# A change to a kernel

A Trainium2 kernel in Tile. Each change is traced through the code before it is run; then its result is given, and at the end why.

## The inputs

From the reference program:

~~~python
D_MODEL = 2048
BATCH = 1
SEQ = 256
DEPTH = 2
N_A_LAYERS = DEPTH // 2
N_B_LAYERS = DEPTH - N_A_LAYERS
RMS_EPS = 1e-6
ROPE_BASE = 10000.0
RET_HEADS = 8
RET_QK_DIM = D_MODEL // RET_HEADS
RET_V_DIM = 2 * D_MODEL // RET_HEADS
RET_CHUNK = 128
MLA_HEADS = D_MODEL // 128
MLA_NOPE_DIM = 128
MLA_ROPE_DIM = 64
MLA_V_DIM = 128
MLA_KV_RANK = 512
MLA_Q_RANK = 3 * MLA_KV_RANK
ATTN_BLOCK = 128
D_FF = 4 * D_MODEL
kernel_name = "yoco_retention_mla_hybrid"
_drawn_inputs = setup_inputs
def setup_inputs(seed: int = 0) -> dict:
    key = jax.random.key(seed)
    ks = jax.random.split(key, 24)
    f32 = jnp.float32
    out_gain = (2.0 * DEPTH) ** -0.5
    def w(k, shape, fan_in, gain=1.0):
        return jax.random.normal(k, shape, f32) * (gain * fan_in ** -0.5)
    def g(k, shape):
        return 1.0 + 0.02 * jax.random.normal(k, shape, f32)
    nA, nB = N_A_LAYERS, N_B_LAYERS
    ret_in_width = 2 * RET_HEADS * RET_QK_DIM + 2 * RET_HEADS * RET_V_DIM
    x = jax.random.normal(ks[0], (BATCH, SEQ, D_MODEL), f32)
    offset = jax.random.randint(ks[1], (BATCH, 1), 0, 1024, dtype=jnp.int32)
    positions = offset + jnp.arange(SEQ, dtype=jnp.int32)[None, :]
    return {
        "x": x,
        "positions": positions,
        "norm_mix": g(ks[2], (DEPTH, D_MODEL)),
        "norm_mlp": g(ks[3], (DEPTH, D_MODEL)),
        "ret_w_in": w(ks[4], (nA, D_MODEL, ret_in_width), D_MODEL),
        "ret_w_out": w(ks[5], (nA, RET_HEADS * RET_V_DIM, D_MODEL), RET_HEADS * RET_V_DIM, out_gain),
        "kv_norm_in": g(ks[6], (D_MODEL,)),
        "mla_w_kv_down": w(ks[7], (D_MODEL, MLA_KV_RANK + MLA_ROPE_DIM), D_MODEL),
        "mla_kv_norm": g(ks[8], (MLA_KV_RANK,)),
        "mla_w_kv_up": w(ks[9], (MLA_KV_RANK, MLA_HEADS * (MLA_NOPE_DIM + MLA_V_DIM)), MLA_KV_RANK),
        "mla_k_nope_norm": g(ks[10], (MLA_NOPE_DIM,)),
        "mla_k_pe_norm": g(ks[11], (MLA_ROPE_DIM,)),
        "mla_w_dq": w(ks[12], (nB, D_MODEL, MLA_Q_RANK), D_MODEL),
        "mla_q_norm": g(ks[13], (nB, MLA_Q_RANK)),
        "mla_w_uq": w(ks[14], (nB, MLA_Q_RANK, MLA_HEADS * (MLA_NOPE_DIM + MLA_ROPE_DIM)), MLA_Q_RANK),
        "mla_q_nope_norm": g(ks[15], (nB, MLA_NOPE_DIM)),
        "mla_q_pe_norm": g(ks[16], (nB, MLA_ROPE_DIM)),
        "mla_w_o": w(ks[17], (nB, MLA_HEADS * MLA_V_DIM, D_MODEL), MLA_HEADS * MLA_V_DIM, out_gain),
        "mlp_w1": w(ks[18], (DEPTH, D_MODEL, D_FF), D_MODEL),
        "mlp_w2": w(ks[19], (DEPTH, D_FF, D_MODEL), D_FF, out_gain),
    }
def setup_inputs(seed=0):
    import zlib
    import numpy as np
    out = dict(_drawn_inputs(seed))
    spreads = {}
    factors = {'norm_mix': 4.4,
     'norm_mlp': 3.551,
     'kv_norm_in': 8.0,
     'mla_kv_norm': 8.0,
     'mla_k_nope_norm': 8.0,
     'mla_k_pe_norm': 8.0,
     'mla_q_norm': 8.0,
     'mla_q_nope_norm': 8.0,
     'mla_q_pe_norm': 8.0}
    for name, (base, spread) in spreads.items():
        noise = np.random.default_rng([zlib.crc32(name.encode()), seed]).standard_normal(out[name].shape)
        drawn = base * np.exp(spread * noise) if base else spread * noise
        out[name] = jnp.asarray(drawn.astype(out[name].dtype))
    for name, factor in factors.items():
        out[name] = (out[name] * factor).astype(out[name].dtype)
    return out
~~~

## The kernel

This version passes the check below. Parts that the changes do not touch are left out, as marked.

~~~python
import itertools
import math
from contextlib import ExitStack
import numpy as np
import concourse.bass as bass
import concourse.tile as tile
from concourse import mybir
from concourse._compat import with_exitstack
F32 = mybir.dt.float32
F32R = mybir.dt.float32r
BF16 = mybir.dt.bfloat16
I32 = mybir.dt.int32
AF = mybir.ActivationFunctionType
ALU = mybir.AluOpType
AX = mybir.AxisListType
PSUM = bass.MemoryType.PSUM
P = 128
NT = 2
class Pairs:
    def __init__(self, tiles, sums, kinds):
        self.tiles, self.sums, self.kinds = tiles, sums, kinds
    def __len__(self):
        n = 0
        while n < len(self.tiles) and (n not in self.kinds or self.sums[n] is not None):
            n += 1
        return n
    def __getitem__(self, i):
        return self.tiles[i], self.sums[i]
S = NT * P
D = 2048
KD = D // P
NB = 4
EPS = 1e-6
RH, RDK, RDV = 8, 256, 512
NOPE, ROPE, MV, KVR, QR = 128, 64, 128, 512, 1536
KV_NBS, Q_NB = (320, 256), 384
GROUPS = (4, 4, 4, 4)
THREE, FOUR, HEAD = (3, 5, 7), (1, 3, 5, 7), (2, 4, 6, 7)
PI = math.pi
G_MIX0, G_MLP0, G_KV, G_MIX1, G_MLP1 = 0, 16, 32, 48, 64
G_CKV, G_CQ, G_KN, G_QN, G_ALL = 80, 84, 96, 97, 98
C_INVR, C_INVM, C_MASK, C_ID, C_ALL = 0, 128, 160, 544, 672
MAGIC = 1.5 * 2.0**23
MAGIC_HI = 1.5 * 2.0**35
def _pi_parts():
    two_pi = 2 * PI
    c1 = round(two_pi * 2**9) / 2**9
    c2 = round((two_pi - c1) * 2**23) / 2**23
    return c1, c2, two_pi - c1 - c2
@with_exitstack
def yoco(ctx: ExitStack, tc: tile.TileContext, a):
    nc = tc.nc
    pool = ctx.enter_context(tc.tile_pool(name="sb", bufs=1))
    psum = ctx.enter_context(tc.tile_pool(name="ps", bufs=1, space=PSUM))
    def f2k(shape, name, dtype=F32):
        return pool.tile([P, *shape], dtype, tag="f2k", bufs=14, name=name)
    def small(w, name):
        return pool.tile([P, w], F32, tag="small", bufs=36, name=name)
    def shaped(t, shape):
        v = t[:, : math.prod(shape)]
        return v.rearrange("p (a b) -> p a b", a=shape[0]) if len(shape) == 2 else v
    def bank(tag, shape, name):
        t = psum.tile([P, 512], F32, tag=tag, bufs=4 if tag == "acc" else 2, name=name)
        return shaped(t, shape)
    def two_banks(name):
        return psum.tile([P, 2, 512], F32, tag="at", bufs=1, name=name)
    def act_tile(name, dtype=F32R):
        return pool.tile([P, 2, 2, S], dtype, tag="act", bufs=24, name=name)
    queue = []
    clock, count = [0], itertools.count()
    def later(n, fn):
        queue.append((clock[0] + n, next(count), fn))
    def run_first():
        i = min(range(len(queue)), key=lambda i: queue[i][:2])
        due, _, fn = queue.pop(i)
        fn()
    def tick():
        clock[0] += 1
        while queue and min(q[0] for q in queue) <= clock[0]:
            run_first()
    def need(items, n):
        while len(items) < n:
            run_first()
    gains = pool.tile([P, G_ALL], F32, name="gains")
    cst = pool.tile([P, C_ALL], F32, name="cst")
    pos_i = pool.tile([P, NT], I32, name="pos_i")
    gpe = pool.tile([P, 2 * ROPE], F32, name="gpe")
# ... lines 88 to 90 left out
    neg_half = pool.tile([P, 16], F32, name="neg_half")
# ... lines 92 to 94 left out
    dram = ctx.enter_context(tc.tile_pool(name="dr", bufs=1, space=bass.MemoryType.DRAM))
    x_home = [[dram.tile([P, 512], F32, name=f"xh_{t}_{b}") for b in range(NB)] for t in range(NT)]
    x = [[None] * NB for t in range(NT)]
    def x_tiles(name):
        def bring(b):
            both = act_tile(f"x_{name}{b}", F32)
            for t in range(NT):
                x[t][b] = both[:, t].rearrange("p i s -> p (i s)")
                nc.gpsimd.dma_start(x[t][b], x_home[t][b])
        for b in range(NB):
            later(2 * b, lambda b=b: bring(b))
    def to_home(c, p):
        for j in range(2):
            for t in range(NT):
                for part in c[t][j]:
                    nc.gpsimd.dma_start(x_home[t][2 * p + j], part, accum_op=ALU.add)
    def into_x(done, c, p):
        for j in range(2):
            later(2 * j, lambda j=j: done(2 * p + j, [c[t][j] for t in range(NT)]))
    def gain(col):
        return gains[:, col : col + 1]
    def rstd(total, n, w, name):
        m = small(w, f"{name}_m")
        nc.gpsimd.tensor_scalar(m, total, 1.0 / n, EPS, op0=ALU.mult, op1=ALU.add)
        r = small(w, f"{name}_r")
        nc.gpsimd.tensor_tensor(r, m, neg_half[:, :w], op=ALU.pow)
        return r
    def rstds(total, sizes, name):
        w = total.free_size()
        m, r = small(w, f"{name}_m"), small(w, f"{name}_r")
        view = m.rearrange("p (t i h) -> p t i h", t=NT, i=len(sizes))
        for i, n in enumerate(sizes):
            nc.vector.tensor_scalar(view[:, :, i], total[:, :, i], 1.0 / n, EPS, op0=ALU.mult, op1=ALU.add)
        nc.gpsimd.tensor_tensor(r, m, neg_half[:, :w], op=ALU.pow)
        return r.rearrange("p (t i h) -> p t i h", t=NT, i=len(sizes))
    def square_sum(src, acc, name):
        junk = pool.tile([P, 512], BF16, tag="junk", bufs=1, name=f"{name}_sq")
        nc.scalar.activation(junk[:, : src.free_size()], src, AF.Square, accum_out=acc)
    def split(h, l, src, scale=None):
        if scale is None:
            nc.scalar.copy(h, src)
            nc.vector.tensor_tensor(l, src, h.bitcast(F32), op=ALU.subtract)
        else:
            nc.scalar.activation(h, src, AF.Copy, scale=scale)
            nc.vector.scalar_tensor_tensor(
                l, src, scale, h.bitcast(F32), op0=ALU.mult, op1=ALU.subtract
            )
    def split_act(v, src, scales=(None, None)):
        if scales == (None, None):
            split(v[:, :, 0], v[:, :, 1], src)
        else:
            for j in range(2):
                split(v[:, j, 0], v[:, j, 1], src[:, j], scales[j])
    def transposed(srcs, name):
        tp = bank("tp", [2, S], name)
        for j in range(2):
            for t in range(NT):
                nc.tensor.transpose(tp[:, j, t * P : (t + 1) * P], srcs(t, j), ident)
        return tp
    def stream(w, chunk, cols, name, use, done=None, before=None):
        raw = pool.tile([P, 2048], F32, tag="raw", bufs=4, name=f"{name}_raw")
# ... lines 156 to 158 left out
        for half in range(2):
            wh = pool.tile([P, 1024], F32R, tag="wh", bufs=5, name=f"{name}_wh{half}")
            wl = pool.tile([P, 1024], F32R, tag="wl", bufs=5, name=f"{name}_wl{half}")
# ... lines 162 to 177 left out
        tick()
    def piece(w, chunk, acc, act, g, nk, nb, name, before=None, done=None):
        if before is None:
            need(act, 2 * g + 2)
        def use(half, wh, wl):
            for j in range(2):
                k = g * 4 + half * 2 + j
                rh, rl = (v[:, j * nb : (j + 1) * nb] for v in (wh, wl))
                for t in range(NT):
                    ah, al = (act[k // 2][:, j, i, t * P : (t + 1) * P] for i in range(2))
                    nc.tensor.matmul(acc[t], ah, rh, start=k == 0, stop=False)
                    nc.tensor.matmul(acc[t], ah, rl, start=False, stop=False)
                    nc.tensor.matmul(acc[t], al, rh, start=False, stop=k == nk - 1)
        stream(
            w, chunk, 4 * nb, f"{name}{g}", use, done and (lambda: done(acc)),
            before and (lambda half: before(2 * g + half)),
        )
    def gemm_t(w, chunk0, act, nk, name, done):
        acc = accs(512, name)
        n = nk // 8
# ... lines 198 to 205 left out
                        def low():
                            nc.tensor.matmul(acc[f][:, 0:S], wl[:, cols], a[:, 0], start=False, stop=False)
# ... lines 208 to 215 left out
    def quad(w, chunk, x, mm, name):
        raw = pool.tile([P, 2048], F32, tag="raw", bufs=4, name=f"{name}_raw")
        nc.sync.dma_start(raw, w[chunk])
        v, more = x
        def a(t, k):
            return [v[:, k, i, t * P : (t + 1) * P] for i in range(2)]
        def s(n):
            return [more[:, n // 2, i, n % 2 * P : (n % 2 + 1) * P] for i in range(2)]
        b = raw.rearrange("p (i n) -> p i n", i=4)
        def parts(src, part):
            n = src.free_size() // 512
            wh, wl = (
                pool.tile([P, 2, 512], F32R, tag=f"w{i}", bufs=5, name=f"{name}_w{i}{part}")[:, :n] for i in "hl"
            )
            split(wh, wl, src)
            return [[i[:, j] for i in (wh, wl)] for j in range(n)]
# ... lines 232 to 257 left out
        mm("c21", a(1, 1), u4)
    def gemm_pair(w, chunk0, act, kinds, name, done):
        made = {}
        total, count = {}, {}
        for seven in kinds:
            for key in ("c11", "c12", "c21"):
                total[key] = total.get(key, 0) + (1 if seven else 2)
            for key in ("p1", "p5", "p6", "p7") if seven else ("c22", "c22"):
                total[key] = total.get(key, 0) + 1
        def get(key):
            if key not in made:
                if key in ("p6", "p7"):
                    both = two_banks(f"{name}_p67")
                    made["p6"], made["p7"] = both[:, 0], both[:, 1]
                else:
                    made[key] = bank("tp" if key[0] == "p" else "acc", [512], f"{name}_{key}")
            return made[key]
        def mm(key, lhs, rhs):
            dst, n = get(key), count.get(key, 0)
            count[key] = n + 1
            (ah, al), (bh, bl) = lhs, rhs
            nc.tensor.matmul(dst, ah, bh, start=n == 0, stop=False)
            nc.tensor.matmul(dst, ah, bl, start=False, stop=False)
            nc.tensor.matmul(dst, al, bh, start=False, stop=n == total[key] - 1)
        for i in range(len(kinds)):
            need(act, i + 1)
            v, more = act[i]
            quad(w, chunk0 + i, (v, more if kinds[i] else None), mm, f"{name}{i}")
            if i == len(kinds) - 1:
                queue.append((clock[0] + 1, -1, lambda: pair_out(made, name, done)))
            tick()
    def pair_out(c, name, done):
        o = {}
        for key in ("c22", "c12", "c11", "c21", "p1", "p5"):
            o[key] = f2k([512], f"{name}_{key}")
            nc.scalar.copy(o[key], c[key])
        v, u = (f2k([512], f"{name}_{i}") for i in "vu")
        nc.vector.tensor_tensor(v, c["p6"], o["p1"], op=ALU.add)
        nc.vector.tensor_tensor(u, c["p7"], v, op=ALU.add)
        def rest():
            nc.vector.tensor_tensor(v, o["p5"], v, op=ALU.subtract)
            nc.vector.tensor_tensor(o["p5"], o["p5"], u, op=ALU.subtract)
            done([[(o["c11"], o["p1"]), (o["c12"], v)], [(o["c21"], u), (o["c22"], o["p5"])]])
        later(1, rest)
    def summed(c):
        for row in c:
            for block in row:
                nc.vector.tensor_tensor(block[0], block[0], block[1], op=ALU.add)
        return [[block[0] for block in row] for row in c]
    def with_sums(blocks, name):
        blocks = blocks.rearrange("p j (t n) -> p (j t) n", t=NT)
        sums = f2k([4, P], f"{name}_sum")
        nc.vector.tensor_tensor(sums[:, 0:2], blocks[:, 0:2], blocks[:, 1:4:2], op=ALU.subtract)
        nc.vector.tensor_tensor(sums[:, 2], sums[:, 1], blocks[:, 0], op=ALU.subtract)
        nc.vector.tensor_tensor(sums[:, 3], blocks[:, 2], sums[:, 2], op=ALU.add)
        more = act_tile(f"{name}_more")
        split_act(more, sums.rearrange("p (j t) n -> p j (t n)", j=2))
        return more
    def accs(nb, name):
        return [bank("acc", [nb], f"{name}_acc{t}") for t in range(NT)]
    def gemm(w, chunk0, act, nk, nb, name, done, before=None):
        acc = accs(nb, name)
        n = nk // 4
        for g in range(n - 1):
            piece(w, chunk0 + g, acc, act, g, nk, nb, name, before)
        last_piece(w, chunk0, acc, act, nk, nb, name, done, before)
    def last_piece(w, chunk0, acc, act, nk, nb, name, done, before=None):
        g = nk // 4 - 1
        piece(w, chunk0 + g, acc, act, g, nk, nb, name, before, done)
    def gemm_blocks(w, chunk_of, act, nk, name, done):
        n = nk // 4
        first = [accs(512, f"{name}{b}") for b in range(2)]
        for b in range(2):
            for g in range(n - 1):
                piece(w, chunk_of(b) + g, first[b], act, g, nk, 512, f"{name}{b}")
        for b in range(2):
            last_piece(w, chunk_of(b), first[b], act, nk, 512, f"{name}{b}", lambda acc, b=b: done(b, acc))
        for b in range(2, NB):
            gemm(w, chunk_of(b), act, nk, 512, f"{name}{b}", lambda acc, b=b: done(b, acc))
    def x_block_t(blocks, b, g0s, outs, name, sums):
        for k2 in range(2):
            tp = transposed(
                lambda t, j: blocks[t][:, (2 * k2 + j) * P : (2 * k2 + j + 1) * P], f"{name}_tp{b}{k2}"
            )
            for g0, out in zip(g0s, outs):
                scales = [gain(g0 + b * 4 + k2 * 2 + j) for j in range(2)]
                v = act_tile(f"{name}{g0}_{b}{k2}")
                if not sums:
                    split_act(v, tp, scales)
                    out.append(v)
                elif 2 * b + k2 in FOUR:
                    u = f2k([2, S], f"{name}u_{b}{k2}")
                    for j in range(2):
                        nc.scalar.activation(u[:, j], tp[:, j], AF.Copy, scale=scales[j])
                    split_act(v, u)
                    out.append((v, with_sums(u, f"{name}{b}{k2}")))
                else:
                    split_act(v, tp, scales)
                    out.append((v, None))
    def x_rstd(ss, name):
        r = []
        for t in range(NT):
            tot = small(1, f"{name}_tot{t}")
            nc.vector.reduce_sum(tot, ss[t], axis=AX.X)
            r.append(rstd(tot, D, 1, f"{name}{t}"))
        return r
    def add_to_x(acc, b, ss, name):
        for t in range(NT):
            for part in acc[t] if isinstance(acc[t], tuple) else (acc[t],):
                nc.vector.tensor_tensor(x[t][b], part, x[t][b], op=ALU.add)
            if ss is not None:
                square_sum(x[t][b], ss[t][:, b : b + 1], f"{name}_{t}{b}")
    def into_next(ss, g0s, outs, r, name, sums=False):
        def done(b, acc):
            add_to_x(acc, b, ss, name)
            blocks = [x[t][b] for t in range(NT)]
            for t in range(NT):
                nc.gpsimd.dma_start(x_home[t][b], blocks[t])
            later(1, lambda: x_block_t(blocks, b, g0s, outs, name, sums))
            if b == NB - 1:
                r.extend(x_rstd(ss, name))
        return done
    c1, c2, c3 = _pi_parts()
    pos_f = pool.tile([P, NT], F32, name="pos_f")
    def sincos(inv, w, name, pos_f=pos_f):
        n = NT * w
        def f2k(shape, name):
            return shaped(act_tile(name, F32).rearrange("p j i s -> p (j i s)"), shape)
# ... lines 386 to 390 left out
        for i in range(2):
            nc.gpsimd.tensor_scalar(k[:, i], flat, 1 / (2 * PI), 0.25 * i, op0=ALU.mult, op1=ALU.add)
        nc.gpsimd.tensor_scalar(k, k, MAGIC, -MAGIC, op0=ALU.add, op1=ALU.add)
        kh = f2k([2, n], f"{name}_kh")
        nc.gpsimd.tensor_scalar(kh, k, MAGIC_HI, -MAGIC_HI, op0=ALU.add, op1=ALU.add)
        kl = f2k([2, n], f"{name}_kl")
        nc.gpsimd.tensor_tensor(kl, k, kh, op=ALU.subtract)
        r = f2k([2, n], f"{name}_rr")
        both = flat.unsqueeze(1).to_broadcast([P, 2, n])
        part = f2k([2, n], f"{name}_part")
        def less(dst, src, kk, c):
            nc.gpsimd.tensor_scalar(part, kk, c, None, op0=ALU.mult)
            nc.gpsimd.tensor_tensor(dst, src, part, op=ALU.subtract)
        less(r, both, kh, c1)
        for kk, c in ((kl, c1), (kh, c2), (kl, c2), (k, c3)):
            less(r, r, kk, c)
        nc.gpsimd.tensor_scalar(r[:, 1], r[:, 1], PI / 2, None, op0=ALU.add)
        nc.gpsimd.tensor_scalar(k, r, 1 / (2 * PI), MAGIC, op0=ALU.mult, op1=ALU.add)
        nc.gpsimd.tensor_scalar(k, k, -MAGIC, None, op0=ALU.add)
        for c in (c1, c2 + c3):
            less(r, r, k, c)
        lim = 3.1415925
        nc.gpsimd.tensor_scalar(r, r, lim, -lim, op0=ALU.min, op1=ALU.max)
        def finish(zero):
            sc = f2k([2, n], f"{name}_sc")
            nc.scalar.activation(sc, r, AF.Sin, bias=zero)
            return sc.rearrange("p i (t w) -> p i t w", t=NT)
        return finish
    scale = (NOPE + ROPE) ** -0.5
    rope_tab = pool.tile([P, 2, S], F32, name="rope_tab")
    pe_tabs = [[pool.tile([P, 2, ROPE], F32, name=f"petab{t}{i}") for i in range(2)] for t in range(NT)]
    gqn = pool.tile([P, 1], F32, name="gqn")
# ... lines 423 to 437 left out
    def ret_tables():
        nc.vector.tensor_copy(pos_f, pos_i)
        ret_sc.append(sincos(cst[:, C_INVR : C_INVR + 128], 128, "tr"))
    def scale_tables():
        r0.extend(x_rstd(ss0, "n0"))
        zero = small(1, "no_turn")
        nc.gpsimd.tensor_scalar(zero, r0[1], 0.0, None, op0=ALU.mult)
        no_turn.append(zero)
        sc = ret_sc[0](zero)
        scaled = f2k([2, NT, P], "tr_scaled")
        for t in range(NT):
            nc.vector.tensor_scalar(scaled[:, :, t], sc[:, :, t], r0[t], None, op0=ALU.mult)
        def turn():
            nc.scalar.copy(rope_tab, transposed(lambda t, j: scaled[:, j, t], "tr_tp"))
        later(2, turn)
    act0, sums0, r0, ret_sc, mla_sc, no_turn = [], [], [], [], [], []
    def first_inputs(c):
# ... lines 455 to 460 left out
        if c in HEAD:
            def again():
                t = f2k([2, S], f"x0s_{c}")
                nc.sync.dma_start(t, a["xt"][:, 2 * c : 2 * c + 2, :])
                def sum_up():
                    for j in range(2):
                        nc.scalar.activation(t[:, j], t[:, j], AF.Copy, scale=gain(G_MIX0 + 2 * c + j))
                    sums0[c] = with_sums(t, f"a0s_{c}")
                later(2, sum_up)
            later({2: 21, 4: 15, 6: 17, 7: 19}[c], again)
    ss0 = [small(NB, f"ss0_{t}") for t in range(NT)]
    def x_in(t, b):
        return a["x"][t * P : (t + 1) * P, b * 512 : (b + 1) * 512]
    def load_x(b):
        for t in range(NT):
            x0 = f2k([512], f"x0_{t}{b}")
            nc.sync.dma_start(x0, x_in(t, b))
            square_sum(x0, ss0[t][:, b : b + 1], f"n0_{t}{b}")
            nc.gpsimd.dma_start(x_home[t][b], x0)
    def start(half):
        first_inputs(half)
        if half == 3:
            nc.sync.dma_start(pos_i, a["pos"])
            nc.sync.dma_start(cst, a["cst"])
            nc.sync.dma_start(gpe, a["gpe"])
        if half == 5:
            ret_tables()
        if half == 7:
            for b in range(NB):
                later(2 + b, lambda b=b: load_x(b))
            later(6, scale_tables)
    def ret_rope(acc, out, name, wait):
        u = f2k([2, S], f"{name}_u")
        for i in range(2):
            nc.scalar.copy(u[:, i], acc[i][:, S:])
            nc.vector.tensor_tensor(u[:, i], acc[i][:, 0:S], u[:, i], op=ALU.add)
        def rotate():
            q = f2k([2, S], f"{name}_q")
            v = f2k([2, S], f"{name}_v")
            cos = rope_tab[:, 1].unsqueeze(1).to_broadcast([P, 2, S])
            nc.vector.tensor_tensor(q, u, cos, op=ALU.mult)
            for i in range(2):
                nc.vector.tensor_tensor(v[:, i], u[:, 1 - i], rope_tab[:, 0], op=ALU.mult)
            nc.vector.tensor_tensor(q[:, 0], q[:, 0], v[:, 0], op=ALU.subtract)
            nc.vector.tensor_tensor(q[:, 1], q[:, 1], v[:, 1], op=ALU.add)
            out.append(q)
        later(wait, rotate)
    def ret_scores(h, qk, out):
        dec = f2k([S], f"dec{h}")
# ... lines 510 to 525 left out
    def ret_out(h, s, v, gate, y_act):
        o = two_banks(f"o{h}")
        ys = []
        for t in range(NT):
            for m in range(t + 1):
                lo = m * S + (t - m) * P
                sh, sl = (i[:, lo : lo + P] for i in s)
                vh, vl = v[m]
                nc.tensor.matmul(o[:, t], sh, vh, start=m == 0, stop=False)
                nc.tensor.matmul(o[:, t], sh, vl, start=False, stop=False)
                nc.tensor.matmul(o[:, t], sl, vh, start=False, stop=m == t)
        for t in range(NT):
            so = small(1, f"so{h}{t}")
# ... lines 539 to 543 left out
        if h == 0:
            no_move, pos = small(1, "no_move"), small(NT, "pos_m")
            nc.gpsimd.tensor_scalar(no_move, ro, 0.0, None, op0=ALU.mult)
            nc.gpsimd.tensor_scalar(pos, pos_f, no_move, None, op0=ALU.add)
            mla_sc.append(sincos(cst[:, C_INVM : C_INVM + 32], 32, "tm", pos))
            later(25, mla_tables)
        def turn():
            for k2 in range(2):
                tp = transposed(lambda t, j: ys[t][:, (2 * k2 + j) * P : (2 * k2 + j + 1) * P], f"ytp{h}{k2}")
                yt = act_tile(f"y{h}{k2}")
                more = None
                if len(y_act) in (HEAD if h < RH // 2 else THREE[1:]):
                    u = f2k([2, S], f"yu{h}{k2}")
                    nc.scalar.copy(u, tp)
                    split_act(yt, u)
                    more = with_sums(u, f"y{h}{k2}")
                else:
                    split_act(yt, tp)
                y_act.append((yt, more))
        later(2, turn)
    ss = [small(NB, f"ss1_{t}") for t in range(NT)]
    act, r = [], []
    into_n1 = into_next(ss, [G_MLP0], [act], r, "n1", True)
    halves = [[], []]
    def ret_projected(h, qk, gate, v, s):
        wait = 0 if h else 8
        def keyed(acc):
            ret_rope(acc, qk, f"rk{h}", max(wait - 4, 0))
            later(max(wait - 4, 0) + (2 if h else 1), ret_scores(h, qk, s))
        gemm_t(a["ret_w_qk"], h * 2, act0, KD, f"rq{h}", lambda acc: ret_rope(acc, qk, f"rq{h}", max(wait - 2, 0)))
        gemm_t(a["ret_w_qk"], (RH + h) * 2, act0, KD, f"rk{h}", keyed)
    def ret_valued(src, h, s, v, gate):
        for t in range(NT):
            vh = f2k([512], f"vh{h}{t}", F32R)
            vl = f2k([512], f"vl{h}{t}", F32R)
            split(vh, vl, src[t], r0[t])
            v.append((vh, vl))
        later(1, lambda: ret_out(h, s, v, gate, halves[h // 4]))
    def ret_out_half(i):
        w = a["ret_w_out"]
        if i:
            x_tiles("ro")
        for p in range(2):
            kinds = THREE[1:] if i else HEAD
            def done(c, p=p):
                into_x(into_n1, c, p) if i else to_home(c, p)
            gemm_pair(w, p * 16 + 8 * i, halves[i], [k in kinds for k in range(8)], f"ro{i}{p}", done)
    for h in range(RH):
        qk, gate, v, s = [], [], [], []
        if h == 0:
            def gated(acc, gate=gate):
                src = [f2k([512], f"gate_raw{t}") for t in range(NT)]
                for t in range(NT):
                    nc.scalar.copy(src[t], acc[t])
                def silu():
                    for t in range(NT):
                        g = f2k([512], f"gate0{t}")
                        nc.scalar.activation(g, src[t], AF.Silu, scale=r0[t])
                        gate.append(g)
                later(8, silu)
            gemm(a["ret_w_gv0"], 0, act0, KD, 512, "rg0", gated, start)
            ret_projected(h, qk, gate, v, s)
# ... lines 606 to 610 left out
        def paired(c, h=h, gate=gate, v=v, s=s):
            c = summed(c)
            for t in range(NT):
                nc.scalar.activation(c[t][0], c[t][0], AF.Silu, scale=r0[t])
                gate.append(c[t][0])
            ret_valued([c[t][1] for t in range(NT)], h, s, v, gate)
# ... lines 617 to 619 left out
        need(r0, NT)
        kinds = HEAD if h > 1 else HEAD[1:]
        gemm_pair(
            a["ret_w_gv"], (h - 1) * 8, Pairs(act0, sums0, kinds), [k in kinds for k in range(8)], f"rp{h}", paired
        )
    ret_out_half(1)
    def mlp(layer, act, r, done):
        w1, w2 = a[f"mlp_w1_{layer}"], a[f"mlp_w2_{layer}"]
        f0 = 0
        for gi, nf in enumerate(GROUPS):
            hid, blocks = [], []
            last = gi == len(GROUPS) - 1
            def up(c, p, hid=hid, blocks=blocks, last=last):
                need(r, NT)
                c = summed(c)
                for t in range(NT):
                    for i in range(2):
                        nc.scalar.activation(c[t][i], c[t][i], AF.Relu, scale=r[t])
                def turn(i):
                    for q in (2 * i, 2 * i + 1):
                        name = f"hid{layer}_{p}{q}"
                        tp = transposed(
                            lambda t, j: c[t][q // 2][:, (q % 2 * 2 + j) * P : (q % 2 * 2 + j + 1) * P], f"{name}_tp"
                        )
                        u = f2k([2, S], f"{name}_u")
                        nc.scalar.activation(u, tp, AF.Square)
                        v = act_tile(name)
                        split_act(v, u)
                        blocks.append((v, with_sums(u, name) if len(blocks) in (THREE if last else FOUR) else None))
                        hid.append(v)
                later(0, lambda: turn(0))
                later(1, lambda: turn(1))
            for p in range(f0 // 2, (f0 + nf) // 2):
                kinds = THREE[not (p or layer) :] if p % 2 or not p else FOUR
                gemm_pair(
                    w1, p * 8, act, [i in kinds for i in range(8)], f"u{layer}_{p}", lambda c, p=p, up=up: up(c, p)
                )
            if last:
                x_tiles(f"mlp{layer}")
            for p in range(2):
                if last and p and layer:
                    for b in (2, 3):
                        need(hid, 2 * nf)
                        gemm(
                            a["mlp_w2t"], (b - 2) * nf, hid, 4 * nf, 512, f"d{layer}_{gi}{b}",
                            lambda acc, b=b: done(b, acc),
                        )
                    continue
                def add(c, p=p, last=last):
                    into_x(done, c, p) if last else to_home(c, p)
                kinds = [i in (FOUR if p and not last else THREE) for i in range(2 * nf)]
                gemm_pair(w2, p * 32 + 2 * f0, blocks, kinds, f"d{layer}_{gi}{p}", add)
            f0 += nf
    ss = [small(NB, f"ss2_{t}") for t in range(NT)]
    act_kv, act_q, r2 = [], [], []
    mlp(0, act, r, into_next(ss, [G_KV, G_MIX1], [act_kv, act_q], r2, "n2"))
    def pe_rope(dst, u, src, t, i, heads):
        def tab(j, lo, n):
            return pe_tabs[t][i][:, j, lo : lo + n].unsqueeze(1).to_broadcast([P, heads, n])
        nc.vector.tensor_tensor(dst, src, tab(0, 0, 64), op=ALU.mult)
        nc.vector.tensor_tensor(u[:, :, 0:32], src[:, :, 32:64], tab(1, 0, 32), op=ALU.mult)
        nc.vector.tensor_tensor(u[:, :, 32:64], src[:, :, 0:32], tab(1, 32, 32), op=ALU.mult)
        nc.vector.tensor_tensor(dst, dst, u, op=ALU.add)
    down = [[], []]
    sck = [small(2, f"sck{t}") for t in range(NT)]
    rc, ckv = [], []
    kpe_t = pool.tile([P, 2, S], F32R, name="kpe_t")
    def downed(acc, b):
        need(r2, NT)
        for t in range(NT):
            d = f2k([KV_NBS[b]], f"down{t}{b}")
            nc.scalar.activation(d, acc[t], AF.Copy, scale=r2[t])
            down[t].append(d)
            square_sum(d[:, 0:S], sck[t][:, b : b + 1], f"ck{t}{b}")
# ... lines 694 to 696 left out
        for t in range(NT):
# ... lines 698 to 708 left out
            for i in range(2):
                nc.scalar.copy(parts[:, 0, i], kp[:, 0, 0])
            nc.vector.tensor_tensor(parts[:, 1, 0], kp[:, 0, 0], parts[:, 0, 0].bitcast(F32), op=ALU.subtract)
            nc.vector.memset(parts[:, 1, 1].bitcast(F32), 0.0)
            kps.append(parts.bitcast(F32))
        def turn():
            tp = transposed(lambda t, j: kps[t][:, j].rearrange("p h c -> p (h c)"), "kpe_tp")
            nc.scalar.copy(kpe_t, tp)
            for k2 in range(2):
                tp = transposed(lambda t, j: down[t][k2][:, j * P : (j + 1) * P], f"ckvtp{k2}")
                v = act_tile(f"ckv{k2}")
                split_act(v, tp, [gain(G_CKV + 2 * k2 + j) for j in range(2)])
                ckv.append(v)
        later(2, turn)
    first = [accs(n, f"kd{b}") for b, n in enumerate(KV_NBS)]
    for rows in (range(2), range(2, 4)):
        for b, n in enumerate(KV_NBS):
            for g in rows:
                piece(
                    a[f"mla_w_kv_down_{b}"], g, first[b], act_kv, g, KD, n, f"kd{b}",
                    done=(lambda acc, b=b: downed(acc, b)) if g == 3 else None,
                )
    ssq = [small(3, f"ssq{t}") for t in range(NT)]
    cq, rq = [], []
    def queried(acc, b):
        cqb = []
        for t in range(NT):
            c = f2k([512], f"cq{b}{t}")
            nc.scalar.activation(c, acc[t], AF.Copy, scale=r2[t])
            square_sum(c, ssq[t][:, b : b + 1], f"cq{b}{t}")
            cqb.append(c)
            if b == 2:
                tot = small(1, f"cqtot{t}")
                nc.vector.reduce_sum(tot, ssq[t], axis=AX.X)
                rq.append(rstd(tot, QR, 1, f"cq{t}"))
        def turn():
            for k2 in range(2):
                tp = transposed(lambda t, j: cqb[t][:, (2 * k2 + j) * P : (2 * k2 + j + 1) * P], f"cqtp{b}{k2}")
                v = act_tile(f"cq{b}{k2}")
                split_act(v, tp, [gain(G_CQ + b * 4 + 2 * k2 + j) for j in range(2)])
                cq.append(v)
        later(1, turn)
    for b in range(3):
        gemm(a["mla_w_dq"], b * 4, act_q, KD, 512, f"dq{b}", lambda acc, b=b: queried(acc, b))
    k_t, v_s, vs = [], [], []
    def keyed(acc, b):
        if b % 2 == 0:
            vs.append(act_tile(f"v{b}", F32))
        vt = vs[-1][:, b % 2].rearrange("p t (h c) -> p t h c", h=2)
        v_s.append(vt)
        kr = []
        s2 = small(2 * NT, f"skn{b}").rearrange("p (t i h) -> p t i h", t=NT, i=1)
        for t in range(NT):
            src = acc[t].rearrange("p (h c) -> p h c", h=2)
            k = f2k([2, 2, NOPE], f"kn{b}{t}")
            nc.scalar.activation(k[:, 0], src[:, :, 0:NOPE], AF.Copy, scale=rc[t])
            nc.scalar.activation(vt[:, t], src[:, :, NOPE:], AF.Copy, scale=rc[t])
            nc.vector.tensor_tensor(k[:, 1], k[:, 0], k[:, 0], op=ALU.mult)
            nc.vector.reduce_sum(s2[:, t, 0], k[:, 1], axis=AX.X)
            kr.append(k)
        rn = rstds(s2, [NOPE], f"kn{b}")
        for t in range(NT):
            k = kr[t]
            nc.vector.tensor_tensor(
                k[:, 1], k[:, 0], rn[:, t, 0].unsqueeze(2).to_broadcast([P, 2, NOPE]), op=ALU.mult
            )
        def turn():
            tp = transposed(lambda t, j: kr[t][:, 1, j], f"kntp{b}")
            kt = act_tile(f"kt{b}")
            split(kt[:, 0], kt[:, 1], tp, gain(G_KN))
            k_t.append(kt)
        later(2, turn)
    for b in range(8):
        gemm(a["mla_w_kv_up"], b, ckv, 4, 512, f"ku{b}", lambda acc, b=b: keyed(acc, b))
    nc.vector.tensor_scalar(gqn, gain(G_QN), scale, None, op0=ALU.mult)
    o_act = []
    def query(acc, b):
        qr, qu = [], []
        sq = small(4 * NT, f"sq{b}").rearrange("p (t i h) -> p t i h", t=NT, i=2)
        for t in range(NT):
            q = f2k([2, 192], f"qs{b}{t}")
            nc.scalar.activation(q.rearrange("p h c -> p (h c)"), acc[t], AF.Copy, scale=rq[t])
            u = f2k([2, 192], f"qu{b}{t}")
            nc.scalar.activation(u.rearrange("p h c -> p (h c)"), acc[t], AF.Square, scale=rq[t])
            nc.vector.reduce_sum(sq[:, t, 0], u[:, :, 0:NOPE], axis=AX.X)
            nc.vector.reduce_sum(sq[:, t, 1], u[:, :, NOPE:], axis=AX.X)
            qu.append((q, u))
        r = rstds(sq, [NOPE, ROPE], f"qn{b}")
        for t in range(NT):
            q, u = qu[t]
            for i, cols in enumerate((slice(0, NOPE), slice(NOPE, NOPE + ROPE))):
                n = cols.stop - cols.start
                nc.vector.tensor_tensor(
                    q[:, :, cols], q[:, :, cols], r[:, t, i].unsqueeze(2).to_broadcast([P, 2, n]), op=ALU.mult
                )
            flat = u.rearrange("p h c -> p (h c)")
            pe = flat[:, 0 : 2 * ROPE]
            tmp = flat[:, 2 * ROPE : 4 * ROPE].rearrange("p (h c) -> p h c", h=2)
            pe_rope(pe.rearrange("p (h c) -> p h c", h=2), tmp, q[:, :, NOPE:], t, 1, 2)
            parts = f2k([2, 2, ROPE], f"qpp{b}{t}", F32R)
            pe = pe.rearrange("p (h c) -> p h c", h=2)
            nc.vector.tensor_copy(parts[:, :, 0], pe)
            nc.vector.tensor_tensor(parts[:, :, 1], pe, parts[:, :, 0].bitcast(F32), op=ALU.subtract)
            qr.append((q, parts.bitcast(F32)))
        def turn():
            tp = transposed(lambda t, j: qr[t][0][:, j, 0:NOPE], f"qntp{b}")
            raw = f2k([2, S], f"qt{b}")
            nc.scalar.activation(raw, tp, AF.Copy, scale=gqn)
            qt = [f2k([2, S], f"qt{b}{i}", F32R) for i in range(2)]
            split(qt[0], qt[1], raw)
            tp = transposed(lambda t, j: qr[t][1][:, j].rearrange("p i c -> p (i c)"), f"qptp{b}")
            qpe = f2k([2, S], f"qpe{b}", F32R)
            nc.scalar.copy(qpe, tp)
            later(3, lambda: score(b, qt, qpe))
        later(3, turn)
    def score(b, qt, qpe):
        sc = two_banks(f"s{b}")
        for hh in range(2):
            for t in range(NT):
                dst = sc[:, hh, t * P : t * P + (t + 1) * P]
                qs = slice(t * P, (t + 1) * P)
                n = (t + 1) * P
                qh, ql = (i[:, hh, qs] for i in qt)
                kh, kl = (k_t[b][:, i, hh, :n] for i in range(2))
                nc.tensor.matmul(dst, qh, kh, start=True, stop=False)
                nc.tensor.matmul(dst, qh, kl, start=False, stop=False)
                nc.tensor.matmul(dst, ql, kh, start=False, stop=False)
                for i in range(2):
                    nc.tensor.matmul(dst, qpe[:, hh, qs], kpe_t[:, i, :n], start=False, stop=i == 1)
        p = [f2k([2, (t + 1) * P], f"p{b}{t}") for t in range(NT)]
        for t in range(NT):
            cols = slice(t * P, t * P + (t + 1) * P)
            cut = mask[:, cols].unsqueeze(1).to_broadcast([P, 2, (t + 1) * P])
            nc.vector.tensor_tensor(p[t], sc[:, :, cols], cut, op=ALU.add)
        neg = small(4, f"mx{b}")
        den = small(4, f"den{b}")
        inv = small(4, f"inv{b}")
        for t in range(NT):
            nc.vector.tensor_reduce(neg[:, 2 * t : 2 * t + 2], p[t], axis=AX.X, op=ALU.max, negate=True)
        for t in range(NT):
            for hh in range(2):
                i = 2 * t + hh
                view = p[t][:, hh]
                nc.scalar.activation(view, view, AF.Exp, bias=neg[:, i : i + 1], accum_out=den[:, i : i + 1])
        nc.vector.reciprocal(inv, den)
        for t in range(NT):
            for hh in range(2):
                i = 2 * t + hh
                view = p[t][:, hh]
                nc.scalar.activation(view, view, AF.Copy, scale=inv[:, i : i + 1])
        def turn():
            pt = []
            for hh in range(2):
                tp = bank("tp", [3 * P], f"ptp{b}{hh}")
                for i, src in enumerate((p[0][:, hh], p[1][:, hh, 0:P], p[1][:, hh, P:])):
                    nc.tensor.transpose(tp[:, i * P : (i + 1) * P], src, ident)
                o = f2k([3 * P], f"pt{b}{hh}")
                nc.scalar.copy(o, tp)
                pt.append(o)
            later(2, lambda: values(b, pt))
        later(3, turn)
    def values(b, pt):
        o = bank("tp", [2, S], f"ao{b}")
        for hh in range(2):
            nc.tensor.matmul(o[:, hh], v_s[b][:, 0, hh], pt[hh][:, 0:S], start=True, stop=False)
            nc.tensor.matmul(o[:, hh, P:S], v_s[b][:, 1, hh], pt[hh][:, S:], start=False, stop=True)
        v = act_tile(f"ot{b}")
        split_act(v, o)
        o_act.append(v)
    for b in range(8):
        gemm(a["mla_w_uq"], b * 3, cq, 12, Q_NB, f"uq{b}", lambda acc, b=b: query(acc, b))
    ss = [small(NB, f"ss3_{t}") for t in range(NT)]
    act, r = [], []
    x_tiles("wo")
    gemm_blocks(a["mla_w_o"], lambda b: b * 4, o_act, KD, "wo", into_next(ss, [G_MLP1], [act], r, "n3", True))
    def finish(b, acc):
        add_to_x(acc, b, None, "")
        for t in range(NT):
            nc.sync.dma_start(a["out"][t * P : (t + 1) * P, b * 512 : (b + 1) * 512], x[t][b])
    mlp(1, act, r, finish)
    while queue:
        run_first()
def _chunks(w, nb, kb=4):
    k, n = w.shape
    w = w.reshape(k // (kb * P), kb, P, n // nb, nb).transpose(3, 0, 2, 1, 4)
    return np.ascontiguousarray(w).reshape(-1, P, kb * nb)
def _quads(w):
    k, n = w.shape
    w = w.reshape(k // 256, 2, P, n // 1024, 2, 512).transpose(3, 0, 2, 1, 4, 5)
    w = np.stack([w[:, :, :, 0, 0], w[:, :, :, 0, 1], w[:, :, :, 1, 1], w[:, :, :, 1, 0]], axis=3)
    return np.ascontiguousarray(w).reshape(-1, P, 2048)
# ... lines 900 to 916 left out
def kernel(**inputs):
# ... lines 918 to 921 left out
    def cols(v):
        return v.reshape(-1, P).T
    mix, mlp = g["norm_mix"], g["norm_mlp"]
    gains = np.concatenate(
        [cols(v) for v in (
            mix[0], mlp[0], g["kv_norm_in"], mix[1], mlp[1], g["mla_kv_norm"], g["mla_q_norm"][0],
            g["mla_k_nope_norm"], g["mla_q_nope_norm"][0],
        )], axis=1)
# ... lines 930 to 935 left out
    arrays = {
        "x": x,
        "xt": x.T.reshape(KD, P, S).transpose(1, 0, 2),
        "pos": g["positions"].reshape(NT, P).T,
        "gains": gains,
        "gpe": np.broadcast_to(gpe, (P, 2 * ROPE)),
        "cst": cst,
        "decay": dec,
        "ret_w_qk": _chunks(w_in[:, : 2 * RH * RDK], RDK, 8),
        "ret_w_gv0": _chunks(gv[:, 0].reshape(D, 2 * RDV), RDV),
        "ret_w_gv": _quads(gv[:, 1:].reshape(D, (RH - 1) * 2 * RDV)),
        "ret_w_out": _quads(g["ret_w_out"][0]),
        "mla_w_kv_up": _chunks(g["mla_w_kv_up"], 512),
        "mla_w_dq": _chunks(g["mla_w_dq"][0], 512),
        "mla_w_uq": _chunks(g["mla_w_uq"][0], Q_NB),
        "mla_w_o": _chunks(g["mla_w_o"][0], 512),
    }
    down = g["mla_w_kv_down"]
    arrays["mla_w_kv_down_0"] = _chunks(np.concatenate([down[:, :256], down[:, 512:]], axis=1), KV_NBS[0])
    arrays["mla_w_kv_down_1"] = _chunks(down[:, 256:512], KV_NBS[1])
    for i in range(2):
        arrays[f"mlp_w1_{i}"] = _quads(g["mlp_w1"][i])
        arrays[f"mlp_w2_{i}"] = _quads(g["mlp_w2"][i])
    arrays["mlp_w2t"] = _chunks(g["mlp_w2"][1][-512 * GROUPS[-1] :, 1024:], 512)
    arrays = {n: np.ascontiguousarray(v) for n, v in arrays.items()}
    nc = bacc.Bacc("TRN2", target_bir_lowering=False, num_devices=1)
    aps = {
        n: nc.dram_tensor(f"in_{n}", v.shape, mybir.dt.from_np(v.dtype), kind="ExternalInput").ap()
        for n, v in arrays.items()
    }
    aps["out"] = nc.dram_tensor("out_0", (S, D), F32, kind="ExternalOutput").ap()
# ... lines 967 to 971 left out
~~~

## The check

Each version is built for the chip and then run in the instruction-level simulator with its race detector on. The run must end, and the outputs must be finite and agree with the reference within bounds. A version can fail by a data race, a semaphore race, a deadlock, NaN or inf, wrong values, a read of memory that it has not written, or a refusal by the build. The simulator fills memory that was never written with NaN and refuses most reads of bytes that still belong to an earlier tile. Tile gives a tile its slot at its first write; tiles of one tag take their slots in the order in which the code first writes them, while other ready work may be reordered; a deadlock over slots is found when the kernel is built.

## Change 1, to the kernel above

~~~diff
--- before.py
+++ after.py
@@ -35,7 +35,7 @@
 NOPE, ROPE, MV, KVR, QR = 128, 64, 128, 512, 1536
 KV_NBS, Q_NB = (320, 256), 384
 GROUPS = (4, 4, 4, 4)
-THREE, FOUR, HEAD = (3, 5, 7), (1, 3, 5, 7), (2, 4, 6, 7)
+THREE, FOUR, HEAD, QUERY = (3, 5, 7), (1, 3, 5, 7), (2, 4, 6, 7), (4, 5, 6, 7)
 PI = math.pi
 G_MIX0, G_MLP0, G_KV, G_MIX1, G_MLP1 = 0, 16, 32, 48, 64
 G_CKV, G_CQ, G_KN, G_QN, G_ALL = 80, 84, 96, 97, 98
@@ -334,23 +334,23 @@
             last_piece(w, chunk_of(b), first[b], act, nk, 512, f"{name}{b}", lambda acc, b=b: done(b, acc))
         for b in range(2, NB):
             gemm(w, chunk_of(b), act, nk, 512, f"{name}{b}", lambda acc, b=b: done(b, acc))
-    def x_block_t(blocks, b, g0s, outs, name, sums):
+    def x_block_t(blocks, b, g0s, outs, name, kinds):
         for k2 in range(2):
             tp = transposed(
                 lambda t, j: blocks[t][:, (2 * k2 + j) * P : (2 * k2 + j + 1) * P], f"{name}_tp{b}{k2}"
             )
-            for g0, out in zip(g0s, outs):
+            for g0, out, sums in zip(g0s, outs, kinds):
                 scales = [gain(g0 + b * 4 + k2 * 2 + j) for j in range(2)]
                 v = act_tile(f"{name}{g0}_{b}{k2}")
                 if not sums:
                     split_act(v, tp, scales)
                     out.append(v)
-                elif 2 * b + k2 in FOUR:
+                elif 2 * b + k2 in sums:
                     u = f2k([2, S], f"{name}u_{b}{k2}")
                     for j in range(2):
                         nc.scalar.activation(u[:, j], tp[:, j], AF.Copy, scale=scales[j])
                     split_act(v, u)
-                    out.append((v, with_sums(u, f"{name}{b}{k2}")))
+                    out.append((v, with_sums(u, f"{name}{g0}_{b}{k2}")))
                 else:
                     split_act(v, tp, scales)
                     out.append((v, None))
@@ -367,13 +367,13 @@
                 nc.vector.tensor_tensor(x[t][b], part, x[t][b], op=ALU.add)
             if ss is not None:
                 square_sum(x[t][b], ss[t][:, b : b + 1], f"{name}_{t}{b}")
-    def into_next(ss, g0s, outs, r, name, sums=False):
+    def into_next(ss, g0s, outs, r, name, kinds):
         def done(b, acc):
             add_to_x(acc, b, ss, name)
             blocks = [x[t][b] for t in range(NT)]
             for t in range(NT):
                 nc.gpsimd.dma_start(x_home[t][b], blocks[t])
-            later(1, lambda: x_block_t(blocks, b, g0s, outs, name, sums))
+            later(1, lambda: x_block_t(blocks, b, g0s, outs, name, kinds))
             if b == NB - 1:
                 r.extend(x_rstd(ss, name))
         return done
@@ -563,7 +563,7 @@
         later(2, turn)
     ss = [small(NB, f"ss1_{t}") for t in range(NT)]
     act, r = [], []
-    into_n1 = into_next(ss, [G_MLP0], [act], r, "n1", True)
+    into_n1 = into_next(ss, [G_MLP0], [act], r, "n1", [FOUR])
     halves = [[], []]
     def ret_projected(h, qk, gate, v, s):
         wait = 0 if h else 8
@@ -645,7 +645,7 @@
                         nc.scalar.activation(u, tp, AF.Square)
                         v = act_tile(name)
                         split_act(v, u)
-                        blocks.append((v, with_sums(u, name) if len(blocks) in (THREE if last else FOUR) else None))
+                        blocks.append((v, with_sums(u, name) if len(blocks) in (THREE if last and not layer else FOUR) else None))
                         hid.append(v)
                 later(0, lambda: turn(0))
                 later(1, lambda: turn(1))
@@ -667,12 +667,12 @@
                     continue
                 def add(c, p=p, last=last):
                     into_x(done, c, p) if last else to_home(c, p)
-                kinds = [i in (FOUR if p and not last else THREE) for i in range(2 * nf)]
+                kinds = [i in (FOUR if (layer if last else p) else THREE) for i in range(2 * nf)]
                 gemm_pair(w2, p * 32 + 2 * f0, blocks, kinds, f"d{layer}_{gi}{p}", add)
             f0 += nf
     ss = [small(NB, f"ss2_{t}") for t in range(NT)]
     act_kv, act_q, r2 = [], [], []
-    mlp(0, act, r, into_next(ss, [G_KV, G_MIX1], [act_kv, act_q], r2, "n2"))
+    mlp(0, act, r, into_next(ss, [G_KV, G_MIX1], [act_kv, act_q], r2, "n2", [(), QUERY]))
     def pe_rope(dst, u, src, t, i, heads):
         def tab(j, lo, n):
             return pe_tabs[t][i][:, j, lo : lo + n].unsqueeze(1).to_broadcast([P, heads, n])
@@ -719,7 +719,7 @@
                 v = act_tile(f"ckv{k2}")
                 split_act(v, tp, [gain(G_CKV + 2 * k2 + j) for j in range(2)])
                 ckv.append(v)
-        later(2, turn)
+        later(3, turn)
     first = [accs(n, f"kd{b}") for b, n in enumerate(KV_NBS)]
     for rows in (range(2), range(2, 4)):
         for b, n in enumerate(KV_NBS):
@@ -730,11 +730,11 @@
                 )
     ssq = [small(3, f"ssq{t}") for t in range(NT)]
     cq, rq = [], []
-    def queried(acc, b):
+    def queried(src, b, wait, dst=None):
         cqb = []
         for t in range(NT):
-            c = f2k([512], f"cq{b}{t}")
-            nc.scalar.activation(c, acc[t], AF.Copy, scale=r2[t])
+            c = dst[t] if dst else f2k([512], f"cq{b}{t}")
+            nc.scalar.activation(c, src[t], AF.Copy, scale=r2[t])
             square_sum(c, ssq[t][:, b : b + 1], f"cq{b}{t}")
             cqb.append(c)
             if b == 2:
@@ -747,9 +747,14 @@
                 v = act_tile(f"cq{b}{k2}")
                 split_act(v, tp, [gain(G_CQ + b * 4 + 2 * k2 + j) for j in range(2)])
                 cq.append(v)
-        later(1, turn)
-    for b in range(3):
-        gemm(a["mla_w_dq"], b * 4, act_q, KD, 512, f"dq{b}", lambda acc, b=b: queried(acc, b))
+        later(wait, turn)
+    def queried_pair(c):
+        c = summed(c)
+        for j in range(2):
+            block = [c[t][j] for t in range(NT)]
+            queried(block, j, 1 + j, block)
+    gemm_pair(a["mla_w_dq"], 0, act_q, [k in QUERY for k in range(8)], "dq0", queried_pair)
+    gemm(a["mla_w_dq2"], 0, [v for v, _ in act_q], KD, 512, "dq2", lambda acc: queried(acc, 2, 1))
     k_t, v_s, vs = [], [], []
     def keyed(acc, b):
         if b % 2 == 0:
@@ -819,8 +824,8 @@
             tp = transposed(lambda t, j: qr[t][1][:, j].rearrange("p i c -> p (i c)"), f"qptp{b}")
             qpe = f2k([2, S], f"qpe{b}", F32R)
             nc.scalar.copy(qpe, tp)
-            later(3, lambda: score(b, qt, qpe))
-        later(3, turn)
+            later((3, 2, 1)[max(b - 5, 0)], lambda: score(b, qt, qpe))
+        later(3 if b < 7 else 2, turn)
     def score(b, qt, qpe):
         sc = two_banks(f"s{b}")
         for hh in range(2):
@@ -865,26 +870,33 @@
                 o = f2k([3 * P], f"pt{b}{hh}")
                 nc.scalar.copy(o, tp)
                 pt.append(o)
-            later(2, lambda: values(b, pt))
-        later(3, turn)
+            later(2 if b < 6 else 1, lambda: values(b, pt))
+        later(3 if b < 6 else 2, turn)
     def values(b, pt):
         o = bank("tp", [2, S], f"ao{b}")
         for hh in range(2):
             nc.tensor.matmul(o[:, hh], v_s[b][:, 0, hh], pt[hh][:, 0:S], start=True, stop=False)
             nc.tensor.matmul(o[:, hh, P:S], v_s[b][:, 1, hh], pt[hh][:, S:], start=False, stop=True)
+        u = f2k([2, S], f"ou{b}")
+        nc.scalar.copy(u, o)
         v = act_tile(f"ot{b}")
-        split_act(v, o)
+        split_act(v, u)
         o_act.append(v)
     for b in range(8):
         gemm(a["mla_w_uq"], b * 3, cq, 12, Q_NB, f"uq{b}", lambda acc, b=b: query(acc, b))
     ss = [small(NB, f"ss3_{t}") for t in range(NT)]
     act, r = [], []
     x_tiles("wo")
-    gemm_blocks(a["mla_w_o"], lambda b: b * 4, o_act, KD, "wo", into_next(ss, [G_MLP1], [act], r, "n3", True))
+    gemm_blocks(a["mla_w_o"], lambda b: b * 4, o_act, KD, "wo", into_next(ss, [G_MLP1], [act], r, "n3", [FOUR]))
     def finish(b, acc):
-        add_to_x(acc, b, None, "")
-        for t in range(NT):
-            nc.sync.dma_start(a["out"][t * P : (t + 1) * P, b * 512 : (b + 1) * 512], x[t][b])
+        for t in range(NT):
+            cuts = 2 if b == NB - 1 and t == NT - 1 else 1
+            n = 512 // cuts
+            for i in range(cuts):
+                for part in acc[t] if isinstance(acc[t], tuple) else (acc[t],):
+                    y = x[t][b][:, i * n : (i + 1) * n]
+                    nc.vector.tensor_tensor(y, part[:, i * n : (i + 1) * n], y, op=ALU.add)
+                nc.sync.dma_start(a["out"][t * P : (t + 1) * P, b * 512 + i * n : b * 512 + (i + 1) * n], y)
     mlp(1, act, r, finish)
     while queue:
         run_first()
@@ -946,7 +958,8 @@
         "ret_w_gv": _quads(gv[:, 1:].reshape(D, (RH - 1) * 2 * RDV)),
         "ret_w_out": _quads(g["ret_w_out"][0]),
         "mla_w_kv_up": _chunks(g["mla_w_kv_up"], 512),
-        "mla_w_dq": _chunks(g["mla_w_dq"][0], 512),
+        "mla_w_dq": _quads(g["mla_w_dq"][0][:, :1024]),
+        "mla_w_dq2": _chunks(g["mla_w_dq"][0][:, 1024:], 512),
         "mla_w_uq": _chunks(g["mla_w_uq"][0], Q_NB),
         "mla_w_o": _chunks(g["mla_w_o"][0], 512),
     }
~~~

### Trace

1. The hunks, in order.
 - Constants: adds `QUERY = (4, 5, 6, 7)`.
 - `x_block_t`: takes one kinds entry per output. This touches tags "act" (24 slots), "f2k" (14) and "tp" (2 banks).
 - `into_next`: passes `kinds` through.
 - `into_n1`: `[FOUR]`.
 - `up` in `mlp`: blocks that carry sums become FOUR for layer 1's last group.
 - Second-matrix `kinds` in `mlp`: layer 1's last group becomes FOUR. The products sit in PSUM tags "acc", "tp" and "at".
 - Layer 0 into the MLA part: `[(), QUERY]`.
 - `downed`: its turn moves from 2 to 3 ticks.
 - `queried`/`queried_pair`: blocks 0 and 1 come from one `gemm_pair`, block 2 from `gemm` on `mla_w_dq2`.
 - `query`, `score`, `values`: shorter delays for late b, and a new f2k tile `ou`.
 - `wo`: `[FOUR]`.
 - `finish`: the last block is cut into two halves.
 - Host: `mla_w_dq` as quads, `mla_w_dq2` as chunks.

2. `x_block_t`. Do both call forms keep their meaning? For `[FOUR]`, `zip(g0s, outs, kinds)` has one triple and `2 * b + k2 in sums` is the old test. For `[(), QUERY]`, the kv output has `sums == ()`, so `out.append(v)` leaves bare tiles for `piece`. The q output appends pairs, with sums at 4 to 7, which are b = 2 and 3. Both outputs read the same `tp` before its bank is freed. The meaning is kept.

3. "act" slots at the end of layer 0. The last group holds 8 hid tiles plus 3 sums (THREE), and x holds 4. Blocks 0 and 1 add 4 kv and 4 q tiles, giving 23 of 24. After the second pair the 11 hid tiles go. Then 8 + 8 + 4 sums + 4 x tiles = 24 at most, which fits.

4. `gemm_pair(a["mla_w_dq"], 0, act_q, ...)`. Does every seven-kind index have sums? Kinds are true at 4 to 7, and `act_q` has `more` at exactly 4 to 7. The host slice `[:, :1024]` with `_quads` gives 2048/256 = 8 chunks of [128, 2048], matching chunks 0 to 7. The slice `[:, 1024:]` with `_chunks(…, 512)` gives 4 chunks, matching `nk // 4 = 4`. `[v for v, _ in act_q]` is built after the pair's `need(act, 8)`, so it holds 8 tiles. The inside of `quad` is partly left out; it is shared with passing calls.

5. `queried_pair`. `summed` returns c[t][j] in SBUF. `nc.scalar.activation(c, src[t], AF.Copy, scale=r2[t])` runs in place, element on element. `downed` already called `need(r2, NT)`. Turns fall due 1 and 2 ticks later, while `dq2` needs four pieces, so `cq` receives block 0, block 1, then block 2. The order is right.

6. Are tp banks free for the moved `downed` turn? The pair's p1 and p5 are first written in quad 4. Even if the turn came later, its transposes would only wait: the pair reads `act_q`, not `ckv`. No cycle arises there. `stream`, which calls `done`, is partly left out and does not alter that argument.

7. Attention delays, with Q the tick of b=5's `query`.
 - b=5: turn Q+3, score Q+6, probabilities' turn Q+9, values Q+11.
 - b=6: turn Q+6, score Q+8, then Q+10, values Q+11, queued after b=5's.
 - b=7: turn Q+8, score Q+9, then Q+11, values Q+12.

 `o_act` stays in the order of b. "at" has one slot, and each score tile is released by its mask adds without help from a later score. `ou` is written by `nc.scalar.copy` from PSUM and read by the split.

8. `finish`. For b=3, t=1, `cuts = 2` and n = 256. Each half adds all its parts and then stores columns b*512+i*256 onward. Coverage is complete and each DMA reads finished bytes.

9. `mlp`, layer 0. `FOUR if (layer if last else p) else THREE` gives THREE in the last group and p's choice otherwise, as before. Nothing changes in layer 0, nor in the non-last groups of layer 1.

10. `mlp`, layer 1, last group, p = 0. The kinds were THREE and are now FOUR = (1, 3, 5, 7). `blocks` has sums at 1, 3, 5, 7, so no None is unpacked. When are the transposes that feed blocks 4 to 7 traced, though? Let the second up pair (p = 7) end at clock T.
 - Tick T runs `pair_out`, which ends in `later(1, rest)`, due at T+1.
 - `x_tiles` only queues.
 - The w2 pair starts. `need(act, 1)` already holds, since blocks 0 to 3 came from up pair 6. Quad 0 is traced with kind False: "c" banks only.
 - Tick T+1: `rest` calls `up`, which queues `later(0, lambda: turn(0))` and `later(1, lambda: turn(1))`. `turn(0)` runs in this tick and makes blocks 4 and 5.
 - Quad 1: `need(act, 2)` holds and forces nothing. The kind is True, so `get` makes p1 and p5 with `bank("tp" if key[0] == "p" else "acc", ...)`. Each has one product per seven-kind quad by `total`.
 - Tick T+2: `turn(1)` traces the transposes for blocks 6 and 7, each through `bank("tp", [2, S], name)`.

11. Can those transposes get a bank? Tag "tp" has `bufs` 2 and "tiles of one tag are first written in the order in which the code writes them". p1 and p5 take both slots in quad 1, ahead of the tiles of `turn(1)`. A p tile is released after its last accessor, `nc.scalar.copy(o[key], c[key])` in `pair_out`. That copy waits for the accumulation to close with `stop=n == total[key] - 1`. With four seven-kind quads, the closing product is quad 7's. Quad 7 reads `blocks[7]`, which comes from `turn(1)`'s transpose, and that transpose waits for a "tp" slot. The cycle is transpose of block 7 → release of p1 or p5 → quad 7 → transpose of block 7.

12. Could reordering break it? Quads 3 and 5 can proceed early, but quad 7 cannot without block 7. First writes within "tp" cannot be exchanged. `quad`'s partly left out lines could order the products within a quad, but quad 1 makes its p products before the tick in any order, as `gemm_pair` counts one p1 and one p5 for it.

13. Contrast with the old constants. With THREE the first p product is in quad 3, traced after tick T+3, so `turn(1)` at T+2 gets its banks first. In non-last groups p = 0 still uses THREE, and p = 1 with FOUR starts after all eight blocks exist. Only the altered branch puts FOUR directly behind an up pair.

14. Weighing. The other changes close: shapes, order, act slots and attention order. The cycle of step 11 is in the slot order itself, so it holds on every schedule, and slot deadlocks are found at build time, before any value could be wrong. The forecast is a deadlock over the two "tp" banks in layer 1's last down pair.

Verdict before the run: it deadlocks (chance of passing: 5 in 100).

### Result

The version deadlocked.

~~~text
DeadlockException: Deadlock detected!
Tile hid1_72_tp_21587 (needed by I-21588, InstMatmult from kernel.py::152) is waiting for a slot of tag 'tp' of pool 'ps' (bufs=2); all of that tag's slots are held by d1_30_p1_21545, d1_30_p5_21566.
Tile d1_323_raw_21982 (needed by I-21983, InstDMACopy from kernel.py::157) is waiting for a slot of tag 'raw' of pool 'sb' (bufs=4); all of that tag's slots are held by d1_307_raw_21806, d1_320_raw_21866, d1_321_raw_21908, d1_322_raw_21942.
Tile d1_307_wh3_21838 (needed by I-21840, InstTensorCopy from kernel.py::135) is waiting for a slot of tag 'wh' of pool 'sb' (bufs=5); all of that tag's slots are held by d1_306_wh0_21774, d1_306_wh1_21790, d1_307_wh0_21808, d1_307_wh1_21818, d1_307_wh2_21828.
If the tiles on a line above must be live at the same time, raise bufs= for their tag or give some of them another tag.
  line 980, in kernel: with tile.TileContext(nc) as tc:
~~~

## Trying a fix

Step 11 found this fault: hid1_72_tp is the first bank of turn(1), at tick T+2 of step 10, and d1_30_p1 and d1_30_p5 are quad 1's holders of the two "tp" slots. The raw and wh3 lines are tiles queued behind it.

~~~diff
--- before.py
+++ after.py
@@ -649,5 +649,5 @@
                         hid.append(v)
                 later(0, lambda: turn(0))
-                later(1, lambda: turn(1))
+                later(0 if last and layer else 1, lambda: turn(1))
             for p in range(f0 // 2, (f0 + nf) // 2):
                 kinds = THREE[not (p or layer) :] if p % 2 or not p else FOUR
~~~

Both turns now run in tick T+1, so the four hid banks are first written before quad 1 asks for p1 and p5, and FOUR stays. Each bank is freed by its Square, already traced. In "act", 8 hid tiles, 4 sums and 4 x tiles make 16 of 24 once the up pair ends. The risks are "f2k" pressure from adjacent turns and a fault in the last gemms or the stores that the deadlock hid; both look small. Chance of passing: 88 in 100.

The patched version gave wrong values.

~~~text
output 0 (1, 256, 2048): relative error 3.375e-01 (under 2e-2 is asked for); farthest at (0, 212, 440): 29.733142852783203 for 11.168204307556152
~~~

### A second try, on top of the first

The build now ends, so the first fault is gone and one it hid shows. Element (212, 440) is only the farthest; the fault is inferred from step 7, whose times ignore `need`. Take it that one tick separates pieces, likely with `query(7)` run just before its tick. Values of 0 to 4 are in `o_act` when wo's g=2 calls `need(act, 6)` at clock Q+9. The queue holds b=6's probability turn (Q+10) and b=5's values (Q+11). `run_first` does not advance the clock, so that turn queues b=6's values at Q+9+1 = Q+10, ahead of b=5's. `o_act[5]` is then head pair 6, multiplied by pair 5's rows of `mla_w_o`. If `query` runs in the tick instead, the same swap occurs. `2 if b < 6 else 1` set it off. A repair must make values run in turn order; one common delay does, keeping the shorter turns.

~~~diff
--- before.py
+++ after.py
@@ -871,5 +871,5 @@
                 nc.scalar.copy(o, tp)
                 pt.append(o)
-            later(2 if b < 6 else 1, lambda: values(b, pt))
+            later(2, lambda: values(b, pt))
         later(3 if b < 6 else 2, turn)
     def values(b, pt):
~~~

With one delay, b=6's values fall due no earlier than b=5's, and the count breaks a tie for b=5; b=7 follows both, so `o_act` keeps the order of b. The pt tiles of one more b may stay live, about 4 to 6 of 14 "f2k" slots, and no "tp" bank stays held between turns. The main risk is another cause of the wrong values, since the message names no intermediate result. Chance of passing: 88 in 100.

The patched version passed the check.

The runs confirm that both deadlock and wrong values are gone; the patched version was not run on a chip. The swap's ticks remain a guess at left-out lines of `stream`. "A repair must make values run in turn order" is too strong: filling `o_act` by index would serve too, if `need` counted only the entries filled without a gap. The patch cures both faults. It gives up one tick between turns in layer 1's last group and the shorter values delay for b=6 and 7. The unequal delays into `score` and its turn remain.

## Why change 1 failed

The deciding rule for the deadlock is that tiles of one tag are first written in code order, which the check states. p1 and p5 leave "tp" only through the copies in `pair_out`, after quad 7's product. Before the change, THREE put the first p product in quad 3, after `turn(1)` had its banks.

The deadlock hid a second fault. `need` calls `run_first`, which takes the entry with the earliest due time and leaves `clock[0]` unchanged. When entries are drawn ahead of time, a follow-up with a shorter delay can fall due before one that an earlier b queued. `values` appends to `o_act` in the order of running, while the wo matmuls pick tiles by position. Before the change every b had the same delays, so the due times and the `count` tie-break kept the order of b. The exact ticks rest on left-out lines of `stream`, but the version with one values delay gives right values.

On a chip. The build stops while the instructions are being ordered, so no program exists and nothing reaches a chip.

The trace in hindsight. The forecast of a deadlock was right, and steps 10 and 11, which decided it, hold. Step 11 closes the cycle through block 7; the message prints block 6, the tile ahead of it in the same cycle. Step 7 is false where it says that `o_act` stays in the order of b: it counts ticks only and leaves out the entries that `need` draws early when wo starts. Step 14 is therefore false where it counts attention order among the changes that close. Steps 4, 6 and 12 touched left-out lines of `quad` or `stream`. The failing build settled neither step 3 nor step 8; the pass of the patched version agrees with both, though no run tested either alone.

To carry over. When a change moves the first use of a long-held PSUM accumulator to an earlier quad, list by tick which transposes of the same tag are traced after it. Where the accumulators hold every slot of the tag until they close, check that none of those transposes feeds the closing product or one that must come before it. When it gives queued steps unequal delays, also check their order where the queue is drained early, if their results are picked by position.
